# A change to a kernel

A Trainium2 kernel in Tile. Each change is traced through the code before it is run; then its result is given, and at the end why.

## The inputs

From the reference program:

~~~python
D_MODEL = 1024
BATCH = 1
SEQ = 256
DEPTH = 2
CHUNK = 64
Q_BLOCK = 128
HEAD_DIM = 64
H_SPARSE = 8
H_FOX = 8
H_IDX = 8
D_IDX = 64
TOPK_MAX = 256
ROPE_THETA = 500000.0
ROT_DIM = HEAD_DIM // 4
ROT_DIM_IDX = D_IDX // 4
D_FF = 2816
CONV_W = 3
N_BRANCH = 2
EPS = 1e-6
NEG_INF = -1e30
W_SPARSE = H_SPARSE * HEAD_DIM
W_FOX = H_FOX * HEAD_DIM
IN_SPLITS = (W_SPARSE, HEAD_DIM, HEAD_DIM, H_IDX * D_IDX, D_IDX, H_IDX,
             W_FOX, W_FOX, W_FOX, H_FOX, N_BRANCH * D_MODEL)
N_IN = W_SPARSE + 2 * HEAD_DIM + H_IDX * D_IDX + D_IDX + H_IDX + 3 * W_FOX + H_FOX + N_BRANCH * D_MODEL
N_BRANCH_2 = 5
BRANCH_W = D_MODEL // 4
HG_HEADS = 4
HG_DK = BRANCH_W // HG_HEADS
HG_CHUNK = 64
CONF_K = 31
SC_K = 3
AT_HEADS = 4
AT_KV_HEADS = 2
AT_HD = BRANCH_W // AT_HEADS
AT_BLOCK = 128
AT_WINDOW = 128
REL_BUCKETS = 32
REL_MAX_DIST = 128
MEM_LEN = 256
MEM_HEADS = 4
MEM_HD = BRANCH_W // MEM_HEADS
IN_WIDTH = sum(IN_COLS)
F32 = jnp.float32
_drawn_inputs = setup_inputs
def setup_inputs(seed=0):
    out = dict(first_inputs(seed))
    for name, value in second_inputs(seed + 1).items():
        if name != "x":
            out[name + "_2"] = value
    return out
def setup_inputs(seed=0):
    import zlib
    import numpy as np
    out = dict(_drawn_inputs(seed))
    spreads = {}
    factors = {'conf_dw_b_2': 10.362,
     'conf_ln_b_2': 18.98,
     'attn_sink_2': 39.475,
     'mem_norm_2': 8.0,
     'hg_lb_logits_2': 7.636,
     'hg_onorm_2': 4.532,
     'conf_ln_g_2': 7.125,
     'rel_bias_2': 4.856}
    for name, (base, spread) in spreads.items():
        noise = np.random.default_rng([zlib.crc32(name.encode()), seed]).standard_normal(out[name].shape)
        drawn = base * np.exp(spread * noise) if base else spread * noise
        out[name] = jnp.asarray(drawn.astype(out[name].dtype))
    for name, factor in factors.items():
        out[name] = (out[name] * factor).astype(out[name].dtype)
    return out
~~~

## The kernel

This version passes the check below. Parts that the changes do not touch are left out, as marked.

~~~python
import math
from contextlib import ExitStack
import numpy as np
import concourse.bass as bass
import concourse.tile as tile
from concourse import mybir
F32 = mybir.dt.float32
F32R = mybir.dt.float32r
BF = mybir.dt.bfloat16
I32 = mybir.dt.int32
U8 = mybir.dt.uint8
AF = mybir.ActivationFunctionType
OP = mybir.AluOpType
AX = mybir.AxisListType
P = 128
T = 256
KD = 8
HP = 300
# ... lines 19 to 27 left out
PACE_D = 3
EPS = 1e-6
# ... lines 30 to 49 left out
    def add(self, name, a):
        a = np.asarray(a)
        self.off[name] = self.n
        self.parts.append(a)
        self.n += a.shape[1]
# ... lines 55 to 94 left out
def host_arrays(inp):
# ... lines 96 to 123 left out
    hp = np.concatenate([np.arange(h * 64, h * 64 + 64) for h in (0, 2, 1, 3)])
    w2 = []
# ... lines 126 to 136 left out
        w2.append(_both(np.concatenate([d[n] for n in W2_ORDER], axis=1), 1024))
# ... lines 138 to 195 left out
def _param_offsets():
    c = _param_cols({k: np.zeros(s, np.float32) for k, s in _Shape.SHAPES.items()})
    return c.off, c.n
class Stream:
    RAW = 3
    SLOTS = 3
    def __init__(self, nc, pool):
        self.nc, self.pool = nc, pool
        self.items = []
        self.raw = {}
        self.hl = {}
# ... lines 207 to 211 left out
        self.nw_done = 0
    def add(self, ap):
        self.items.append(("w", ap, None))
        return len(self.items) - 1
# ... lines 216 to 223 stand in the diff
        return len(self.items) - 1
    def _dma(self):
        while self.dma_i < len(self.items) and self.dma_i < self.piece[0] + self.ahead:
            kind, ap, what = self.items[self.dma_i]
            if kind == "n":
                r = self.pool2.tile([P, 2048], F32, name="plain", bufs=2)
            elif kind == "g" and what[1]:
                r = self.pool2.tile([P, 2048], F32, name=what[1], bufs=5)
            else:
                r = self.pool.tile([P, 2048], F32, name="raw", bufs=self.RAW)
# ... lines 234 to 236 left out
    def _emit(self):
        i, j = self.piece
        if i >= len(self.items):
            return False
# ... lines 241 to 246 stand in the diff
        if kind in "wm" and j == 0:
# ... lines 248 to 266 stand in the diff
        self._dma()
        return True
    def pace(self, n=2):
        for _ in range(n):
            if not self._emit():
                break
    def need(self, i):
        while self.piece[0] <= i:
            assert self._emit(), f"stream item {i} is needed too early"
    def get(self, i):
        self.need(i)
# ... lines 278 to 284 stand in the diff
    PO, npc = _param_offsets()
    DB = dbg if dbg is not None else {}
    cst = es.enter_context(tc.tile_pool(name="cst", bufs=1))
    wp = es.enter_context(tc.tile_pool(name="wp", bufs=1))
    xp = es.enter_context(tc.tile_pool(name="xp", bufs=1))
    sm = es.enter_context(tc.tile_pool(name="sm", bufs=2))
    pp = es.enter_context(tc.tile_pool(name="pp", bufs=8, space=bass.MemoryType.PSUM))
    act, dve, pe = nc.scalar, nc.vector, nc.tensor
    def bank(name="ps"):
        return pp.tile([P, 512], F32, name=name, tag="ps")
    def dump(name, ap):
        if name in DB:
            nc.gpsimd.dma_start(DB[name], ap)
# ... lines 298 to 300 left out
    gm = tc.tile_pool(name="gm", bufs=1)
    gmp = gm.__enter__()
# ... lines 303 to 317 left out
    def pc(name, j=0, n=1):
        return pcol[:, PO[name] + j:PO[name] + j + n]
    mhalf = cst.tile([P, 8], F32, name="mhalf")
# ... lines 321 to 331 left out
    ws = Stream(nc, wp)
# ... lines 333 to 335 left out
    def gemv(l, it, tag=None):
        def fn(r, j):
            col = modc[l][:, 2 * it + j:2 * it + j + 1]
            v = r[:, j * 1024:(j + 1) * 1024]
            dve.scalar_tensor_tensor(v, v, 1.0, cb_box[0], op0=OP.mult, op1=OP.mult, accum_out=col)
# ... lines 341 to 348 left out
    def small_tables():
# ... lines 350 to 374 left out
        dump("cs16", cs16)
        dump("sn16", sn16)
    small_tables()
    S = {}
# ... lines 379 to 382 left out
    def stream_block1(l):
        order = []
        for i in W1_ORDER:
            order.append((("w1", l, i), a["w1"][l, i]))
        for i in range(4):
# ... lines 388 to 398 stand in the diff
        assert not todo
        assert not todo
        order = [(("wup", l, 0), a["wup"][l, 0]), (("wup", l, 1), a["wup"][l, 1]),
                 (("wup", l, 2), a["wup"][l, 2])]
        for i in range(3, NPAIR):
            order.append((("wup", l, i), a["wup"][l, i]))
            if i % 2 == 1:
                order.append((("wdn", l, (i - 3) // 2), a["wdn"][l, (i - 3) // 2]))
        order.append((("wdn", l, 10), a["wdn"][l, 10]))
        assert len(order) == 33
        todo = list(gffn[l])
        for n, (key, ap) in enumerate(order):
            S[key] = ws.add(ap)
# ... lines 412 to 422 stand in the diff
        for n in BR_ORDER:
            for i in range(4):
                S["wgate", l, n, i] = ws.add(a["wgate"][l, n, i])
                if i == 0:
                    S["wbr", l, n] = ws.add(a["wbr"][l, n])
        for i in range(4):
            S["wo2", l, i] = ws.add(a["wo2"][l, i])
# ... lines 430 to 438 stand in the diff
        pe.matmul(o, al, bh, start=False, stop=stop, skip_group_check=True)
    def split(h, lo, src):
        act.activation(h, src, AF.Copy)
        dve.tensor_tensor(lo, src, h.bitcast(F32), op=OP.subtract)
    def rstd(ss, n, scale, name, add=None):
        v = sm.tile([P, n], F32, name=name + "v")
        y = sm.tile([P, n], F32, name=name + "y")
        if add is None:
            dve.tensor_scalar(v, ss, scale, EPS, op0=OP.mult, op1=OP.add)
        else:
            dve.scalar_tensor_tensor(v, ss, scale, add, op0=OP.mult, op1=OP.add)
        nc.gpsimd.tensor_tensor(y, v, mhalf[:, 0:n], op=OP.pow)
        return y
    def bcast_tok(dst, y, c0=0):
        for t in range(2):
            pe.matmul(dst[:, t * P:(t + 1) * P], y[:, c0 + t:c0 + t + 1].to_broadcast([P, P]),
                      ident, start=(t == 0), stop=(t == 1), skip_group_check=True)
    class Stats:
        def __init__(self):
# ... lines 458 to 463 stand in the diff
                self.ps = bank("st")
            for t in range(2):
                pe.matmul(self.ps[:, n * t:n * t + n], sq[:, t * P:(t + 1) * P], ones[:, 0:1] if w is None else w,
# ... lines 467 to 477 stand in the diff
            else:
# ... lines 479 to 509 stand in the diff
        if form == "B":
            s = slice(i * P, (i + 1) * P)
            mm3(o, wh[:, k, s], wl[:, k, s], xh[:, k, :], xl[:, k, :], start, k == nk - 1)
        else:
            s = slice(i * P, (i + 1) * P)
            mm3(o, xh[:, k, s], xl[:, k, s], wh[:, k, :], wl[:, k, :], start, k == nk - 1)
    def views(key, nk=KD):
        wh, wl = ws.get(S[key])
        return (wh.rearrange("p (k c) -> p k c", k=nk), wl.rearrange("p (k c) -> p k c", k=nk))
    def half_steps(key, form, xs, evac):
        def half(i):
            def f():
                b = bank("mm")
                w = views(key)
                for k in range(KD):
                    grp_k(b[:, 0:T], form, w, xs, i, k, KD, k == 0)
                if i == 1:
                    ws.done(S[key])
# ... lines 528 to 531 left out
    def chunk_steps(key, form, xs, evac, pace=2):
        box = {}
        def half(i):
            def f():
                if i == 0:
                    box["ps"] = bank("mm").rearrange("p (i c) -> p i c", i=2)
                    box["w"] = views(key)
                for k in range(KD):
                    grp_k(box["ps"][:, i, :], form, box["w"], xs, i, k, KD, i == 0 and k == 0)
                if i == 1:
                    ws.done(S[key])
                    evac(box["ps"])
                ws.pace(pace)
            return f
        return [half(0), half(1)]
    late = []
    def chunk5(keys, xs, evac, t_first=False):
        box = {}
        def part(q, t):
            def f():
                if q == 0:
                    box[t] = bank("mm")
                wh, wl = views(keys[q], 4)
                ts = slice(t * P, (t + 1) * P)
                for k in range(4):
                    j = 4 * q + k
                    mm3(box[t], xs[0][:, j, ts], xs[1][:, j, ts], wh[:, k, :], wl[:, k, :], j == 0, j == 7)
                if t == 1:
                    ws.done(S[keys[q]])
                while late:
                    late.pop(0)()
                if q == 1:
                    evac(t, box[t])
                ws.pace()
            return f
        return [part(q, t) for t in range(2) for q in range(2)] if t_first else [
            part(q, t) for q in range(2) for t in range(2)]
    def kmajor5(keys, xs, evac):
        w = [views(k, 4) for k in keys]
        ps = [bank("mm") for _ in range(2)]
        for k in range(KD):
            for t in range(2):
                wh, wl = w[k // 4]
                ts = slice(t * P, (t + 1) * P)
                mm3(ps[t], xs[0][:, k, ts], xs[1][:, k, ts], wh[:, k % 4, :], wl[:, k % 4, :], k == 0, k == KD - 1)
        for t in range(2):
            ws.done(S[keys[t]])
            evac(t, ps[t])
            ws.pace()
    def kmajor(keys, forms, xs, evacs):
        w = [views(k) for k in keys]
        ps = [bank("mm").rearrange("p (i c) -> p i c", i=2) for _ in keys]
# ... lines 584 to 587 left out
        for n, key in enumerate(keys):
# ... lines 589 to 592 left out
    def run(steps, active, hps, per=1):
# ... lines 594 to 611 left out
    def softmax_T(pool, t, nk, logits, pT, sink=None, from_sbuf=False):
# ... lines 613 to 617 left out
        for j in range(2):
            b = bank("lg").rearrange("p (i c) -> p i c", i=2)
            bs.append(b)
            src = logits(j, b)
# ... lines 622 to 651 left out
        for kt in range(nk // P):
# ... lines 653 to 657 left out
            else:
                act.activation(pT[:, kt], b, AF.Copy)
        yield
    km = [cst.tile([P, 2, T], F32, name=f"km{l}") for l in range(2)]
    vm = [cst.tile([P, 2, T], F32, name=f"vm{l}") for l in range(2)]
    fg2 = cst.tile([P, KD, 2], F32, name="fg2")
    dve.memset(fg2[:, :, 0], 1.0)
    dve.tensor_tensor(fg2[:, :, 1], pc("fing", 0, 8), pc("fing", 0, 8), op=OP.mult)
    cb_box.append(cbp)
    hh = xp.tile([P, KD, T], F32R, name="hh")
    hl = xp.tile([P, KD, T], F32R, name="hl")
    H = (hh, hl)
    def norm_rs(st):
        y = rstd(st.ps[:, 0:2], 2, 1.0 / 1024, "rs")
# ... lines 672 to 686 stand in the diff
    ws.pace(1)
    nc.sync.dma_start(x, a["xt"])
    ws.ahead = 8
    ws.pace(3)
    xst = Stats()
    for k in range(KD):
        xst.square(x[:, k, :], k, gather=KD - 1)
    h0 = sp.tile([P, KD, T], F32, name="h0")
    rb0 = norm_rs(xst)
    for k in range(0, KD, 2):
        dve.tensor_tensor(h0[:, k:k + 2, :], x[:, k:k + 2, :], rb0[:, None, :].to_broadcast([P, 2, T]), op=OP.mult)
    A1 = sm.tile([P, KD], F32, name="A1")
    sh1 = sm.tile([P, KD], F32, name="msh")
    for k in range(0, KD, 2):
        ks = slice(k, k + 2)
        ws.need(g_items[0, k // 2])
        dve.tensor_tensor(A1[:, ks], modc[0][:, 8 + k:10 + k], pc("mod_b0", 8 + k, 2), op=OP.add)
        dve.scalar_tensor_tensor(A1[:, ks], A1[:, ks], 1.0, pc("n1g0", k, 2), op0=OP.add, op1=OP.mult)
        dve.tensor_tensor(sh1[:, ks], modc[0][:, ks], pc("mod_b0", k, 2), op=OP.add)
        for i in (k, k + 1):
            act.activation(h0[:, i, :], h0[:, i, :], AF.Identity, bias=sh1[:, i:i + 1], scale=A1[:, i:i + 1])
    for k in range(SPL):
        split(hh[:, k::SPL, :], hl[:, k::SPL, :], h0[:, k::SPL, :])
# ... lines 710 to 741 stand in the diff
        w = ws.get(S["w1", 0, k // 4])
        for t in range(2):
            pe.matmul(ps0[t], h0[:, k, t * P:(t + 1) * P], w[:, k % 4 * 512:(k % 4 + 1) * 512],
                      start=(k == 0), stop=(k == KD - 1), skip_group_check=True)
    for n in range(2):
        del ws.hl[S["w1", 0, n]]
    st_pool.__exit__(None, None, None)
    def lower_bounds():
        lbc = sm.tile([P, 8], F32, name="lbc")
        lmx = sm.tile([P, 4], F32, name="lmx")
        dve.tensor_tensor(lmx, pc("lb0", 0, 4), pc("lb1", 0, 4), op=OP.max)
        for l in range(2):
            dve.tensor_tensor(lbc[:, 4 * l:4 * l + 4], pc(f"lb{l}", 0, 4), lmx, op=OP.subtract)
# ... lines 755 to 796 left out
    def mixer(l):
        b1 = tc.tile_pool(name="b1", bufs=1)
        bp = b1.__enter__()
        at = tc.tile_pool(name="at", bufs=1)
# ... lines 801 to 845 left out
        def sparse():
# ... lines 847 to 850 left out
            for t in range(2):
# ... lines 852 to 874 left out
                for r in range(8):
                    src = sc if r == 0 else wk
# ... lines 877 to 956 left out
        def ev_to(dst, scale=1.0):
# ... lines 958 to 964 left out
        steps = []
# ... lines 966 to 997 left out
        def split_a():
# ... lines 999 to 1001 left out
            for q in "hl":
                t = ap_.tile([P, 2, 10, 64], F32R, name="oa" + q, tag="tk", bufs=2)
                oa.append(t.rearrange("p a b c -> p (a b c)")[:, 0:1024].rearrange("p (k t) -> p k t", k=4))
            for k in range(4):
                split(oa[0][:, k, :], oa[1][:, k, :], oab[0][:, k, :])
        steps.append(split_a)
        for q in range(2):
            for f in range(2):
                steps.append(branch(0, q, f, oa, lambda c: None))
        run(steps, active, HPS_M[l])
        for k in range(4):
            split(hh[:, k, :], hl[:, k, :], oab[1][:, k, :])
# ... lines 1014 to 1019 stand in the diff
        def merge(c):
            m = mg.tile([P, 2, T], F32, name="m", bufs=3)
            dve.tensor_tensor(m, gate[0][c], gate[1][c], op=OP.add)
            split(mh[:, 2 * c:2 * c + 2, :], ml[:, 2 * c:2 * c + 2, :], m)
# ... lines 1024 to 1026 left out
        dump(f"mh{l}", mh.bitcast(F32))
        g1 = mod_part(l, 2, "mg1")
        g1h = sm.tile([P, KD], F32, name="g1h")
        dve.tensor_scalar(g1h, g1, 0.5, None, op0=OP.mult)
        st = Stats()
        def ev_half(c):
            def f(i, ps):
                k = 2 * c + i
                with tc.high_priority(HP):
                    dve.scalar_tensor_tensor(x[:, k, :], ps, g1h[:, k:k + 1], x[:, k, :], op0=OP.mult, op1=OP.add)
                    st.square(x[:, k, :], k, gather=KD - 1)
            return f
        def ev_out(c):
            def f(ps):
                for i in range(2):
                    ev_half(c)(i, ps[:, i, :])
# ... lines 1043 to 1057 stand in the diff
            nc.scalar.dma_start(cb_box[0], row_bcast(a["c"], 1024))
        sc2 = mod_part(l, 4, "msc")
# ... lines 1060 to 1066 stand in the diff
                      skip_group_check=True)
        Z = {}
        def ev_up(j):
            def f(ps):
                o = fp.tile([P, 2, T], F32, name="cv", bufs=3)
                for i in range(2):
                    c = i * NPAIR + j
                    act.activation(o[:, i, :], ps[:, i, :], AF.Identity, bias=pc(f"cb{l}", c), scale=pc(f"cw{l}_2", c))
                for i in range(2):
                    c = i * NPAIR + j
                    dve.scalar_tensor_tensor(o[:, i, 1:T], ps[:, i, 0:T - 1], pc(f"cw{l}_1", c), o[:, i, 1:T],
                                             op0=OP.mult, op1=OP.add)
                    dve.scalar_tensor_tensor(o[:, i, 2:T], ps[:, i, 0:T - 2], pc(f"cw{l}_0", c), o[:, i, 2:T],
                                             op0=OP.mult, op1=OP.add)
                s = fp.tile([P, T], F32, name="si", bufs=3)
# ... lines 1082 to 1088 left out
        def down(i):
            def f():
                wh, wl = views(("wdn", l, i), 2)
                zh, zl = Z.pop(i)
                for n in range(KD):
                    for k in range(2):
                        mm3(acc[n // 2][:, n % 2, :], wh[:, k, n * P:(n + 1) * P], wl[:, k, n * P:(n + 1) * P],
                            zh[:, k, :], zl[:, k, :], False, i == 10 and k == 1)
                ws.done(S["wdn", l, i])
                if i < 10:
                    ws.pace(PACE_D)
            return f
        steps = []
        kmajor([("wup", l, 0), ("wup", l, 1)], "BB", H, [ev_up(0), ev_up(1)])
        active = []
        if l == 0:
            bb = tc.tile_pool(name="bb", bufs=1)
            pb = position_bias(bb.__enter__())
            next(pb)
        steps += chunk_steps(("wup", l, 2), "B", H, ev_up(2))
        for j in range(3, NPAIR):
            steps += chunk_steps(("wup", l, j), "B", H, ev_up(j))
            if j % 2 == 1:
# ... lines 1112 to 1140 stand in the diff
        if l == 1:
            gm.__exit__(None, None, None)
            b2c = tc.tile_pool(name="b2c", bufs=1)
            cp = b2c.__enter__()
            hgc = cp.tile([P, 2, 9, P], F32R, name="hgc")
            hgm = cp.tile([P, 7, P], U8, name="hgm")
            bias = [cp.tile([P, 4, T], F32, name=f"bias{t}") for t in range(2)]
            ld = tc.tile_pool(name="ld", bufs=1)
            lp = ld.__enter__()
            for t in range(2):
                nc.scalar.dma_start(bias[t], bass.AP(tensor=scr.tensor, offset=scr.offset + 255 - P * t,
                                                     ap=[[511, P], [P * 512, 4], [1, T]]))
            hgf = lp.tile([P, 2, 9, P], F32, name="hgf")
            nc.scalar.dma_start(hgf, a["hgc"])
            act.activation(hgc, hgf, AF.Copy)
            hgmf = lp.tile([P, 7, P], F32, name="hgmf")
# ... lines 1157 to 1165 stand in the diff
    dump("bias0", bias[0])
# ... lines 1167 to 1191 stand in the diff
        aq = bp.tile([P, 2, T], F32, name="aq")
        mq = bp.tile([P, 2, T], F32, name="mq")
        aktk = bp.tile([P, 2, P], F32, name="aktk")
        av = bp.tile([P, 2, P], F32, name="av")
# ... lines 1196 to 1199 left out
        hgp = tc.tile_pool(name="hg", bufs=1)
        hp = hgp.__enter__()
        fs = hp.tile([P, 2, 2, T], F32, name="fs", tag="hgA", bufs=3)
# ... lines 1203 to 1212 stand in the diff
                dve.scalar_tensor_tensor(sz[n], sz[n], 1.0, ps, op0=OP.add, op1=OP.mult)
                if n == "s":
                    dve.scalar_tensor_tensor(sz[n], sz[n], 0.5, sc, op0=OP.mult, op1=OP.mult)
# ... lines 1216 to 1224 stand in the diff
            dve.memset(u[:, :, 0:15], 0.0)
            dve.memset(u[:, :, T + 15:T + 30], 0.0)
            dve.scalar_tensor_tensor(u[:, :, 15:T + 15], t, 1.0, ca, op0=OP.add, op1=OP.mult)
            active.append(conv())
        def ev_sv(ps):
# ... lines 1230 to 1232 left out
            for ft in range(2):
                dve.tensor_scalar(sc[:, ft, :], cv[:, ft, 0:T], pc(f"scw{l}", ft), None, op0=OP.mult)
                for k in (1, 2):
                    dve.scalar_tensor_tensor(sc[:, ft, :], cv[:, ft, k:k + T], pc(f"scw{l}", 2 * k + ft),
# ... lines 1237 to 1239 left out
        def hgrn():
            lbo = sm.tile([P, 4], F32, name="lbo")
# ... lines 1242 to 1253 left out
            kk = hp.tile([P, 2, 2, T], F32, name="kk", tag="hgA", bufs=3)
            dve.tensor_scalar(kk, fs, -1.0, 1.0, op0=OP.mult, op1=OP.add)
            dve.tensor_scalar(fs, fs, 2.0 ** -63, None, op0=OP.max)
            act.activation(fs, fs, AF.Ln)
            gh = hp.tile([P, 2, 2, T], F32R, name="gh", tag="hgA", bufs=3)
            act.activation(gh, fs, AF.Copy)
            yield
            kT = [hp.tile([P, 2, T], F32, name=f"kT{d}") for d in range(2)]
            for d in range(2):
                b = bank("tr").rearrange("p (f c) -> p f c", f=2)
# ... lines 1264 to 1266 left out
                act.activation(kT[d], b, AF.Copy)
            gl_ = hp.tile([P, 2, 2, T], F32R, name="gl", tag="hgA", bufs=3)
            dve.tensor_tensor(gl_, fs, gh.bitcast(F32), op=OP.subtract)
            ks = hp.tile([P, 2, T], F32, name="ks", tag="QK", bufs=4)
# ... lines 1271 to 1277 stand in the diff
                    t = 1 - s if cross else s
                    for ft in range(2):
                        for par in range(2):
                            r = slice(64 * par, 64 * par + 64)
                            pe.matmul(b[par][:, 2 * s + ft, :], kt[r, ft, s * P:(s + 1) * P],
                                      qt[r, ft, t * P:(t + 1) * P], start=True, stop=True, skip_group_check=True)
                return b
            for par, b in enumerate(scores(ks, hq, False)):
# ... lines 1286 to 1292 stand in the diff
                        for t in range(2):
                            o = b[:, t * T:(t + 1) * T]
                            if grp < 3:
                                cols = [hgc[:, d, 2 * grp:2 * grp + 2, :]]
                            elif t == 0:
# ... lines 1298 to 1303 left out
                        act.activation(E[:, d, :, ft, :, :].rearrange("p l t c -> p t l c"),
                                       b.rearrange("p (t l c) -> p t l c", t=2, l=2), AF.Exp)
                yield
                for li in range(2):
                    lev = 2 * grp + li
                    h = HG_LEVELS[lev]
                    Q = hp.tile([P, 2, T], F32, name="Q", tag="QK", bufs=4)
# ... lines 1311 to 1315 left out
                    def ev(d):
                        return E[:, d, li].rearrange("p f t c -> p (f t c)")
# ... lines 1318 to 1348 left out
            rb = bank("rb").rearrange("p (f c) -> p f c", f=2)
# ... lines 1350 to 1362 left out
        H2 = (hh, hl)
# ... lines 1364 to 1425 left out
        def conformer(pool):
# ... lines 1427 to 1435 left out
            st = Stats()
            for ft in range(2):
                st.add(q[:, ft, :], ft == 1)
            y = rstd(st.ps[:, 0:2], 2, 1.0 / 256, "rs")
            yield
            rb = bank("rb")
            bcast_tok(rb[:, 0:T], y)
            for ft in range(2):
                dve.scalar_tensor_tensor(c[:, ft, :], c[:, ft, :], pc(f"lng{l}", ft), rb[:, 0:T], op0=OP.mult,
                                         op1=OP.mult)
                dve.tensor_scalar(c[:, ft, :], c[:, ft, :], pc(f"lnb{l}", ft), None, op0=OP.add)
            act.activation(q, c, AF.Tanh, scale=0.5)
# ... lines 1448 to 1450 left out
            dump(f"yc{l}", sz["c"])
            yield
        keys = {n: ("w2", l, i) for n, i in W2I.items()}
        evs = {"hq": ("B", ev_to(hq)), "aq": ("B", ev_to(aq, 0.125)), "mq": ("B", ev_to(mq, 0.125)),
# ... lines 1455 to 1463 stand in the diff
            steps += chunk_steps(keys[n], evs[n][0], H2, evs[n][1])
        run(steps, active, HPS_W[l], R_HG[l])
        dve.scalar_tensor_tensor(sz["h"], sz["h"], 0.5, hg_box[0], op0=OP.mult, op1=OP.mult)
        dump(f"yh{l}", sz["h"])
        hgp.__exit__(None, None, None)
        ap2 = tc.tile_pool(name="at2", bufs=1)
        ap_ = ap2.__enter__()
        m = ap_.tile([P, 2, 1024], F32, name="m")
        ap3 = tc.tile_pool(name="at3", bufs=1)
        ap3_ = ap3.__enter__()
# ... lines 1474 to 1482 left out
        def branch_steps(pos, n):
            box = {}
            def begin():
                if n in (3, 4):
# ... lines 1487 to 1492 stand in the diff
                    mp_ = mp.__enter__()
                    mm_box.extend([mp, mp_.tile([P, KD, T], F32R, name="mh"), mp_.tile([P, KD, T], F32R, name="ml")])
                    gb = mp_.tile([P, 1024], F32, name="gb")
                    nc.scalar.dma_start(gb, row_bcast(a["npost"][l:l + 1], 1024))
                    xt = x_tok
                    if l == 0:
                        xt = mp_.tile([P, 2, 1024], F32, name="xt")
                        for t in range(2):
                            for q in range(2):
                                b = bank("tr")
                                for j in range(4):
                                    pe.transpose(b[:, j * P:(j + 1) * P], x[:, 4 * q + j, t * P:(t + 1) * P], ident)
                                act.activation(xt[:, t, q * 512:(q + 1) * 512], b, AF.Copy)
# ... lines 1506 to 1510 left out
            def after(i):
                def f(t, ps):
# ... lines 1513 to 1520 left out
                    mm = m[:, t, s]
# ... lines 1522 to 1526 left out
                    if pos == 4:
                        def turn():
                            mh, ml = mm_box[1:3]
# ... lines 1530 to 1548 left out
        steps = []
        for pos, n in enumerate(BR_ORDER):
# ... lines 1551 to 1553 left out
        mp, mh, ml, xt, gb = mm_box
        rt = m
        ss = sm.tile([P, 2, 2], F32, name="sso", bufs=1)
# ... lines 1557 to 1559 left out
        def ev_t(c, t, ps):
# ... lines 1561 to 1566 left out
            with tc.high_priority(HP):
                dve.tensor_tensor(s2[:, 0, t:t + 1], ss[:, t, 0:1], ss[:, t, 1:2], op=OP.add)
                y = rstd(s2[:, 0, t:t + 1], 1, 1.0 / 1024, "ro")
                for h, hs in enumerate(halves):
                    o = rt if l == 1 else x_tok
                    dve.scalar_tensor_tensor(o[:, t, hs], rt[:, t, hs], y, xt[:, t, hs], op0=OP.mult, op1=OP.add)
                    if l == 1:
                        nc.sync.dma_start(out[t, :, hs], o[:, t, hs])
                    else:
                        act.activation(rt[:, t, hs], o[:, t, hs], AF.Square, accum_out=sx[:, t, h:h + 1])
                if l == 0:
                    dve.tensor_tensor(s2[:, 1, t:t + 1], sx[:, t, 0:1], sx[:, t, 1:2], op=OP.add)
                    y = rstd(s2[:, 1, t:t + 1], 1, 1.0 / 1024, "rp")
                    for hs in halves:
                        act.activation(rt[:, t, hs], x_tok[:, t, hs], AF.Copy, scale=y)
        for c in range(2):
            for s in chunk5([("wo2", l, 2 * c), ("wo2", l, 2 * c + 1)], (mh, ml), lambda t, ps, c=c: ev_t(c, t, ps),
# ... lines 1584 to 1590 stand in the diff
                    for k in range(KD):
                        pe.transpose(bs[k // 2][:, k % 2, t * P:(t + 1) * P], rt[:, t, k * P:(k + 1) * P], ident)
                for k in range(KD):
                    g, b = pc("npre1", k), bs[k // 2][:, k % 2, :]
                    act.activation(hh[:, k, :], b, AF.Copy, scale=g)
                    dve.scalar_tensor_tensor(hl[:, k, :], b, g, hh[:, k, :].bitcast(F32), op0=OP.mult, op1=OP.subtract)
        mp.__exit__(None, None, None)
        ap2.__exit__(None, None, None)
        lpool.__exit__(None, None, None)
    for l in range(2):
        layer2(l, st)
        if stop == f"b2{l}":
            break
    b2c.__exit__(None, None, None)
    es.close()
def _launch_args(nc, arrays):
    return {k: nc.dram_tensor("in_" + k, v.shape, mybir.dt.from_np(v.dtype), kind="ExternalInput").ap()
            for k, v in arrays.items()}
# ... lines 1609 to 1619 left out
~~~

## The check

Each version is built for the chip and then run in the instruction-level simulator with its race detector on. The run must end, and the outputs must be finite and agree with the reference within bounds. A version can fail by a data race, a semaphore race, a deadlock, NaN or inf, wrong values, a read of memory that it has not written, or a refusal by the build. The simulator fills memory that was never written with NaN and refuses most reads of bytes that still belong to an earlier tile. Tile gives a tile its slot at its first write; tiles of one tag take their slots in the order in which the code first writes them, while other ready work may be reordered; a deadlock over slots is found when the kernel is built.

## Change 1, to the kernel above

~~~diff
--- before.py
+++ after.py
@@ -216,8 +216,8 @@
     def add_n(self, ap):
         self.items.append(("n", ap, None))
         return len(self.items) - 1
-    def add_m(self, ap, fn):
-        self.items.append(("m", ap, fn))
+    def add_m(self, ap, fn, home=None):
+        self.items.append(("m" if home is None else "h", ap, (fn, home)))
         return len(self.items) - 1
     def add_g(self, ap, fn, tag=None):
         self.items.append(("g", ap, (fn, tag)))
@@ -241,6 +241,8 @@
         kind, _, fn = self.items[i]
         if kind in "wm" and j == 0 and self.nw_started - self.nw_done >= self.SLOTS:
             return False
+        if kind == "h" and not fn[1]:
+            return False
         self._dma()
         r = self.raw[i]
         nc = self.nc
@@ -248,19 +250,21 @@
             self.nw_started += 1
             self.hl[i] = (self.pool.tile([P, 2048], F32R, name="wh", bufs=self.SLOTS),
                           self.pool.tile([P, 2048], F32R, name="wl", bufs=self.SLOTS))
+        if kind == "h" and j == 0:
+            self.hl[i] = tuple(fn[1][0].tile([P, 2048], F32R, name="mem" + q) for q in "hl")
         if kind == "w":
             h, lo = self.hl[i]
             s = slice(j * 1024, (j + 1) * 1024)
             nc.scalar.activation(h[:, s], r[:, s], AF.Copy)
             nc.vector.tensor_tensor(lo[:, s], r[:, s], h[:, s].bitcast(F32), op=OP.subtract)
-        elif kind == "m":
-            fn(r, *self.hl[i], j)
+        elif kind in "mh":
+            fn[0](r, *self.hl[i], j)
         elif kind == "g":
             fn[0](r, j)
         else:
             self.hl[i] = r
         j += 1
-        if j == {"w": 2, "g": 2, "n": 1, "m": 4}[kind]:
+        if j == {"w": 2, "g": 2, "n": 1, "m": 4, "h": 4}[kind]:
             del self.raw[i]
             i, j = i + 1, 0
         self.piece = (i, j)
@@ -278,7 +282,7 @@
         return self.hl[i]
     def done(self, i):
         del self.hl[i]
-        self.nw_done += 1
+        self.nw_done += self.items[i][0] != "h"
 def build(tc, a, out, dbg=None, stop=None):
     nc = tc.nc
     es = ExitStack()
@@ -388,11 +392,16 @@
             order.append((("wab", l, i), a["wab"][l, i]))
         for i in range(4):
             order.append((("wo1", l, i), a["wo1"][l, i]))
+        if l == 0:
+            order += [(("mem", 0), None), (("wmem", 0), a["wmem"][0, 0])]
         todo = list(gl[l])
         for n, (key, ap) in enumerate(order):
             if l == 0 and n < 3:
                 for it in START_G[n]:
                     gemv(0, it, "gst")
+            if key[0] == "mem":
+                stream_mem(0)
+                continue
             S[key] = ws.add_n(ap) if l == 0 and n < 2 else ws.add(ap)
             if n >= G_FROM[l] and todo:
                 gemv(*todo.pop(0))
@@ -412,11 +421,10 @@
             if n >= GF_FROM[l] and n % 2 == 0 and todo:
                 gemv(*todo.pop(0))
         assert not todo
-    def stream_mem(l):
-        S["mem", l] = ws.add_m(a["memt"].rearrange("p k t -> p (k t)"),
-                               lambda r, h, lo, j: mem_split(l, r, h, lo, j))
-        for i in range(2):
-            S["wmem", l, i] = ws.add(a["wmem"][l, i])
+    homes = [[], []]
+    def stream_mem(n):
+        S["mem", n] = ws.add_m(a["memt"].rearrange("p k t -> p (k t)"),
+                               lambda r, h, lo, j: mem_split(n, r, h, lo, j), homes[n] if n < 2 else None)
     def stream_block2(l):
         for i in range(17):
             S["w2", l, i] = ws.add(a["w2"][l, i])
@@ -430,9 +438,14 @@
     BR_ORDER = (2, 0, 3, 4, 1)
     for l in range(2):
         stream_block1(l)
-    for l in range(2):
-        stream_mem(l)
-        stream_block2(l)
+        if l == 0:
+            stream_mem(1)
+            S["wmem", 1] = ws.add(a["wmem"][0, 1])
+    stream_block2(0)
+    stream_mem(2)
+    for n in (2, 3):
+        S["wmem", n] = ws.add(a["wmem"][1, n - 2])
+    stream_block2(1)
     def mm3(o, ah, al, bh, bl, start, stop):
         pe.matmul(o, ah, bh, start=start, stop=False, skip_group_check=True)
         pe.matmul(o, ah, bl, start=False, stop=False, skip_group_check=True)
@@ -458,6 +471,7 @@
             self.ps = None
             self.first = True
             self.acc = None
+            self.pool = sm
         def add(self, sq, stop, w=None):
             n = 1 if w is None else 2
             if self.ps is None:
@@ -467,11 +481,11 @@
                           start=self.first, stop=stop, skip_group_check=True)
                 self.first = False
         def square(self, src, k, scale=None, w=None, gather=0):
-            q = sm.tile([P, T], F32, name="sq", bufs=3)
+            q = self.pool.tile([P, T], F32, name="sq", bufs=3)
             self.last = act.activation(q, src, AF.Square, **({} if scale is None else {"scale": scale}))
             if k < gather:
                 if k == 0:
-                    self.acc = sm.tile([P, T], F32, name="sqa", bufs=1)
+                    self.acc = self.pool.tile([P, T], F32, name="sqa", bufs=1)
                     self.head = q
                 else:
                     dve.tensor_tensor(self.acc, self.head if k == 1 else self.acc, q, op=OP.add)
@@ -479,31 +493,35 @@
                 if k == gather and gather:
                     self.add(self.acc, False)
                 self.add(q, k == KD - 1, w)
-    def norm_apply(hh, hl, src, A, B, rsb):
+    def norm_apply(hh, hl, src, A, B, rsb, room=None):
         tmp = {}
-        nf = tc.tile_pool(name="nf", bufs=1)
-        pool = nf.__enter__()
+        ends = [None, None]
+        if room is None:
+            nf = tc.tile_pool(name="nf", bufs=1)
+            pool = nf.__enter__()
         def first(k):
-            h = pool.tile([P, T], F32, name="hf", bufs=3)
+            h = pool.tile([P, T], F32, name="hf", bufs=3) if room is None else room()
             tmp[k] = h
             dve.scalar_tensor_tensor(h, src[:, k, :], A[:, k:k + 1], rsb, op0=OP.mult, op1=OP.mult)
             if B is None:
-                act.activation(hh[:, k, :], h, AF.Copy)
+                ends[0] = act.activation(hh[:, k, :], h, AF.Copy)
             else:
-                act.activation(hh[:, k, :], h, AF.Identity, bias=B[:, k:k + 1])
+                ends[0] = act.activation(hh[:, k, :], h, AF.Identity, bias=B[:, k:k + 1])
         def second(k):
             h = tmp.pop(k)
             if B is None:
-                dve.tensor_tensor(hl[:, k, :], h, hh[:, k, :].bitcast(F32), op=OP.subtract)
+                ends[1] = dve.tensor_tensor(hl[:, k, :], h, hh[:, k, :].bitcast(F32), op=OP.subtract)
             else:
-                dve.scalar_tensor_tensor(hl[:, k, :], h, B[:, k:k + 1], hh[:, k, :].bitcast(F32),
-                                         op0=OP.add, op1=OP.subtract)
+                ends[1] = dve.scalar_tensor_tensor(hl[:, k, :], h, B[:, k:k + 1], hh[:, k, :].bitcast(F32),
+                                                   op0=OP.add, op1=OP.subtract)
         for k in range(KD):
             first(k)
             if k:
                 second(k - 1)
         second(KD - 1)
-        nf.__exit__(None, None, None)
+        if room is None:
+            nf.__exit__(None, None, None)
+        return ends
     def grp_k(o, form, w, xs, i, k, nk, start):
         wh, wl = w
         xh, xl = xs
@@ -672,15 +690,18 @@
         rb = bank("rb")
         bcast_tok(rb[:, 0:T], y)
         return rb[:, 0:T]
-    def norm_from(st, A, B):
+    def norm_from(st, A, B, ev=None):
         with tc.high_priority(HP):
-            norm_apply(hh, hl, x, A, B, norm_rs(st))
-    def norm1(l, st):
+            ends = norm_apply(hh, hl, x, A, B, norm_rs(st))
+        if ev is not None:
+            with tc.issue_after(ends[0].ins), tc.issue_after(ends[1].ins):
+                ev()
+    def norm1(l, st, ev=None):
         sc1 = mod_part(l, 1, "msc")
         A1 = sm.tile([P, KD], F32, name="A1")
         dve.scalar_tensor_tensor(A1, sc1, 1.0, pc(f"n1g{l}", 0, 8), op0=OP.add, op1=OP.mult)
         sh1 = mod_part(l, 0, "msh")
-        norm_from(st, A1, sh1)
+        norm_from(st, A1, sh1, ev)
     st_pool = tc.tile_pool(name="start", bufs=1)
     sp = st_pool.__enter__()
     ws.pool2, ws.ahead = sp, 1
@@ -710,32 +731,40 @@
     ws.ahead = ws.RAW
     mrs = cst.tile([P, 2], F32, name="mrs")
     mem_st = Stats()
-    def mem_split(l, r, h, lo, j):
+    def mem_split(n, r, h, lo, j):
         for k in (2 * j, 2 * j + 1):
-            g = pc(f"memn{l}", k)
+            g = pc(f"memn{n // 2}", k)
             s = slice(k * T, (k + 1) * T)
             act.activation(h[:, s], r[:, s], AF.Copy, scale=g)
-            if l == 0:
+            if n == 0:
+                mem_st.pool = homes[0][0]
                 mem_st.square(r[:, s], k, gather=KD - 1)
             dve.scalar_tensor_tensor(lo[:, s], r[:, s], g, h[:, s].bitcast(F32), op0=OP.mult, op1=OP.subtract)
-        if l == 0 and j == 3:
+        if n == 0 and j == 3:
             dve.tensor_copy(mrs, rstd(mem_st.ps[:, 0:2], 2, 1.0 / 1024, "rs"))
-    def mem_kv(l, pace=2):
-        xs = views(("mem", l))
-        def ev_k(ps):
-            act.activation(km[l], ps, AF.Copy)
-            b = bank("rb")
-            bcast_tok(b[:, 0:T], mrs)
-            dve.tensor_tensor(km[l], km[l], b[:, None, 0:T].to_broadcast([P, 2, T]), op=OP.mult)
-        def ev_v(ps):
-            for t in range(2):
-                act.activation(vm[l][:, t, :], ps[:, t, :], AF.Copy, scale=mrs[:, t:t + 1])
-        for s in (chunk_steps(("wmem", l, 0), "B", xs, ev_k, pace)
-                  + chunk_steps(("wmem", l, 1), "A", xs, ev_v, pace)):
-            s()
-        ws.done(S["mem", l])
-        dump(f"km{l}", km[l])
-        dump(f"vm{l}", vm[l])
+    def mem_mm(n, item=None):
+        l = n // 2
+        xs = views(("mem", n if item is None else item))
+        w = views(("wmem", n))
+        ps = bank("mm").rearrange("p (i c) -> p i c", i=2)
+        for i in range(2):
+            for k in range(KD):
+                grp_k(ps[:, i, :], "BA"[n % 2], w, xs, i, k, KD, i == 0 and k == 0)
+        ws.done(S["wmem", n])
+        if n != 2:
+            ws.done(S["mem", n if item is None else item])
+        def ev():
+            if n % 2:
+                for t in range(2):
+                    act.activation(vm[l][:, t, :], ps[:, t, :], AF.Copy, scale=mrs[:, t:t + 1])
+                dump(f"vm{l}", vm[l])
+            else:
+                act.activation(km[l], ps, AF.Copy)
+                b = bank("rb")
+                bcast_tok(b[:, 0:T], mrs)
+                dve.tensor_tensor(km[l], km[l], b[:, None, 0:T].to_broadcast([P, 2, T]), op=OP.mult)
+                dump(f"km{l}", km[l])
+        return ev
     lbk = cst.tile([P, 2, 4], F32, name="lbk")
     ps0 = [bank("mm") for _ in range(2)]
     for k in range(KD):
@@ -1014,6 +1043,8 @@
         at.__exit__(None, None, None)
         mp = tc.tile_pool(name="mg", bufs=1)
         mg = mp.__enter__()
+        if l == 0:
+            homes[0].append(mg)
         mh = mg.tile([P, KD, T], F32R, name="mh")
         ml = mg.tile([P, KD, T], F32R, name="ml")
         ob = (hh, hl)
@@ -1043,15 +1074,20 @@
             return f
         kmajor([("wo1", l, 0), ("wo1", l, 1)], "BB", (mh, ml), [ev_out(0), ev_out(1)])
         for c in range(2, 4):
+            if l == 0 and c == 3:
+                ws.need(S["wmem", 0])
             for s in half_steps(("wo1", l, c), "B", (mh, ml), ev_half(c)):
                 s()
+        ev = mem_mm(0) if l == 0 else None
         dump(f"xm{l}", x)
         mp.__exit__(None, None, None)
         b1.__exit__(None, None, None)
-        return st
-    def ffn(l, st, last):
+        return st, ev
+    def ffn(l, st, ev):
         fpool = tc.tile_pool(name="ffn", bufs=1)
         fp = fpool.__enter__()
+        if l == 0:
+            homes[1].append(fp)
         if l == 1:
             lower_bounds()
             cb_box[0] = fp.tile([P, 1024], F32, name="cbp1")
@@ -1060,7 +1096,7 @@
         A2 = sm.tile([P, KD], F32, name="A1")
         dve.scalar_tensor_tensor(A2, sc2, 1.0, pc(f"n2g{l}", 0, 8), op0=OP.add, op1=OP.mult)
         sh2 = mod_part(l, 3, "msh")
-        norm_from(st, A2, sh2)
+        norm_from(st, A2, sh2, ev)
         acc = [bank("acc").rearrange("p (i c) -> p i c", i=2) for _ in range(4)]
         for b in acc:
             pe.matmul(b.rearrange("p i (a c) -> p (i a) c", c=P), zbf, zbf[:, None, :].to_broadcast([P, 4, P]), start=True, stop=False,
@@ -1112,29 +1148,31 @@
                 steps.append(down((j - 3) // 2))
             if l == 0 and j == 4:
                 steps.append(lambda: active.append(pb))
+        steps.append(lambda: ws.need(S["wmem", 1] if l == 0 else S["w2", 0, 1]))
         steps.append(down(10))
         run(steps, active, HPS_F[l])
         if l == 0:
             bb.__exit__(None, None, None)
-        else:
-            mem_kv(0, 0)
         g2 = mod_part(l, 5, "mg1")
+        def upd(k):
+            return dve.scalar_tensor_tensor(x[:, k, :], acc[k // 2][:, k % 2, :], g2[:, k:k + 1], x[:, k, :],
+                                            op0=OP.mult, op1=OP.add)
+        if l == 1:
+            fpool.__exit__(None, None, None)
+            return upd, None
         st = Stats()
         with tc.high_priority(HP):
             for k in range(KD):
-                upd = dve.scalar_tensor_tensor(x[:, k, :], acc[k // 2][:, k % 2, :], g2[:, k:k + 1], x[:, k, :],
-                                               op0=OP.mult, op1=OP.add)
-                if last:
-                    st.square(x[:, k, :], k, w=fg2[:, k, :])
-                else:
-                    st.square(x[:, k, :], k, gather=4)
-        with tc.issue_after(upd.ins), tc.issue_after(st.last.ins):
-            ws.pace(PACE_D)
+                u = upd(k)
+                st.square(x[:, k, :], k, gather=4)
+        with tc.issue_after(u.ins), tc.issue_after(st.last.ins):
+            ev = mem_mm(1)
+            ws.pace(4)
         dump(f"xf{l}", x)
         fpool.__exit__(None, None, None)
-        return st
+        return st, ev
     for l in range(2):
-        st = mixer(l)
+        st, ev = mixer(l)
         if stop == f"mix{l}":
             es.close()
             return
@@ -1157,9 +1195,9 @@
             nc.scalar.dma_start(hgmf, a["hgm"])
             dve.tensor_copy(hgm, hgmf)
             ld.__exit__(None, None, None)
-        st = ffn(l, st, l == 1)
+        st, ev = ffn(l, st, ev)
         if l == 0:
-            norm1(1, st)
+            norm1(1, st, ev)
         if stop == f"ffn{l}":
             es.close()
             return
@@ -1167,25 +1205,7 @@
     dump("bias1", bias[1])
     W2I = {n: i for i, n in enumerate(W2_ORDER)}
     x_tok = x.rearrange("p (t a) c -> p t (a c)", t=2)
-    def layer2(l, st):
-        if l == 0:
-            A = sm.tile([P, KD], F32, name="A1")
-            dve.tensor_tensor(A, pc("fing", 0, 8), pc("npre0", 0, 8), op=OP.mult)
-            with tc.high_priority(HP):
-                ss = sm.tile([P, 2, 2], F32, name="ss4")
-                dve.tensor_copy(ss, st.ps[:, 0:4].rearrange("p (t n) -> p n t", n=2))
-                v1 = sm.tile([P, 2], F32, name="v1")
-                dve.tensor_scalar(v1, ss[:, 0, :], EPS / 1024, EPS * EPS, op0=OP.mult, op1=OP.add)
-                y12 = rstd(ss[:, 1, :], 2, 1.0 / 1024, "rt", add=v1)
-                rb = bank("rb")
-                bcast_tok(rb[:, 0:T], y12)
-                y1 = rstd(ss[:, 0, :], 2, 1.0 / 1024, "rs")
-                rb1 = bank("rb")
-                bcast_tok(rb1[:, 0:T], y1)
-                norm_apply(hh, hl, x, A, None, rb[:, 0:T])
-            for k in range(KD):
-                dve.scalar_tensor_tensor(x[:, k, :], x[:, k, :], pc("fing", k), rb1[:, 0:T], op0=OP.mult,
-                                         op1=OP.mult)
+    def layer2(l, upd):
         lpool = tc.tile_pool(name="b2", bufs=1)
         bp = lpool.__enter__()
         sz = {n: bp.tile([P, 2, T], F32, name="sz" + n) for n in ("h", "c", "s", "a", "m")}
@@ -1203,10 +1223,46 @@
         hv = hp.tile([P, 2, T], F32, name="hv")
         hq = hp.tile([P, 2, T], F32, name="hq")
         active = []
+        HU, rsc = H, [{}, {}]
+        if l == 0:
+            A = sm.tile([P, KD], F32, name="A1")
+            dve.tensor_tensor(A, pc("fing", 0, 8), pc("npre0", 0, 8), op=OP.mult)
+            HU = tuple(hp.tile([P, KD, T], F32R, name="hu" + q, tag=g) for q, g in (("h", "E"), ("l", "ST")))
+            st = Stats()
+            with tc.high_priority(HP):
+                for k in range(KD):
+                    upd(k)
+                    if k % 2 == 0:
+                        q = hp.tile([P, 2, T], F32, name="qx", tag="QK", bufs=4)
+                    act.activation(HU[0][:, k, :], x[:, k, :], AF.Copy, scale=A[:, k:k + 1])
+                    act.activation(q[:, k % 2, :], x[:, k, :], AF.Square)
+                    dve.scalar_tensor_tensor(HU[1][:, k, :], x[:, k, :], A[:, k:k + 1], HU[0][:, k, :].bitcast(F32),
+                                             op0=OP.mult, op1=OP.subtract)
+                    st.add(q[:, k % 2, :], k == KD - 1, fg2[:, k, :])
+                dump("xf1", x)
+                ss = sm.tile([P, 2, 2], F32, name="ss4")
+                dve.tensor_copy(ss, st.ps[:, 0:4].rearrange("p (t n) -> p n t", n=2))
+                v1 = sm.tile([P, 2], F32, name="v1")
+                dve.tensor_scalar(v1, ss[:, 0, :], EPS / 1024, EPS * EPS, op0=OP.mult, op1=OP.add)
+                y12 = rstd(ss[:, 1, :], 2, 1.0 / 1024, "rt", add=v1)
+                y1 = sm.tile([P, 2], F32, name="y1", bufs=1)
+                dve.tensor_scalar(v1, ss[:, 0, :], 1.0 / 1024, EPS, op0=OP.mult, op1=OP.add)
+                nc.gpsimd.tensor_tensor(y1, v1, mhalf[:, 0:2], op=OP.pow)
+            rsc = [{"scale": y12[:, t:t + 1]} for t in range(2)]
+        def norm_b2():
+            rb = bank("rb")
+            bcast_tok(rb[:, 0:T], y12)
+            norm_apply(hh, hl, x, A, None, rb[:, 0:T],
+                       lambda: hp.tile([P, 2, T], F32, name="hf2", tag="QK", bufs=4)[:, 0, :])
+        def norm_x():
+            rb = bank("rb")
+            bcast_tok(rb[:, 0:T], y1)
+            for k in range(KD):
+                dve.scalar_tensor_tensor(x[:, k, :], x[:, k, :], pc("fing", k), rb[:, 0:T], op0=OP.mult, op1=OP.mult)
         def ev_to(dst, scale=1.0):
             return lambda ps: act.activation(dst, ps, AF.Copy, scale=scale)
         def ev_f(t, ps):
-            act.activation(fs[:, :, t, :], ps.rearrange("p (d c) -> p d c", d=2), AF.Sigmoid)
+            act.activation(fs[:, :, t, :], ps.rearrange("p (d c) -> p d c", d=2), AF.Sigmoid, **rsc[t])
         def ev_z(n):
             def f(ps):
                 act.activation(sz[n], ps, AF.Tanh, scale=0.5)
@@ -1216,9 +1272,9 @@
                     dump(f"ys{l}", sz[n])
             return f
         def ev_hi(t, ps):
-            act.activation(hv[:, t, :], ps[:, 0:T], AF.Copy)
-            act.activation(aktk[:, t, :], ps[:, T:T + P], AF.Copy)
-            act.activation(av[:, t, :], ps[:, T + P:2 * T], AF.Copy)
+            act.activation(hv[:, t, :], ps[:, 0:T], AF.Copy, **rsc[t])
+            act.activation(aktk[:, t, :], ps[:, T:T + P], AF.Copy, **rsc[t])
+            act.activation(av[:, t, :], ps[:, T + P:2 * T], AF.Copy, **rsc[t])
         def ev_cb(ps):
             t = bp.tile([P, 2, T], F32, name="tt", tag="tt")
             act.activation(t, ps, AF.Tanh, scale=0.5)
@@ -1271,7 +1327,8 @@
             dve.tensor_tensor(ks, kT[0], kT[1], op=OP.add)
             yield
             yield
-            ST = [hp.tile([P, 2, 4, P], F32, name=f"ST{x_}") for x_ in range(2)]
+            ST = hp.tile([P, 2, 2, 4, P], F32, name="STs", tag="ST")
+            ST = [ST[:, 0], ST[:, 1]]
             def scores(kt, qt, cross):
                 b = [bank("S").rearrange("p (h c) -> p h c", h=4) for _ in range(2)]
                 for s in range(2):
@@ -1286,7 +1343,7 @@
                 act.activation(ST[0][:, par], b, AF.Copy)
             yield
             for grp in range(4):
-                E = hp.tile([P, 2, 2, 2, 2, P], F32, name="E", bufs=1)
+                E = hp.tile([P, 2, 2, 2, 2, P], F32, name="E", tag="E")
                 for d in range(2):
                     for ft in range(2):
                         b = bank("ex")
@@ -1455,9 +1512,11 @@
                "ca": ("B", ev_to(ca, 0.5)), "cb": ("B", ev_cb), "sc": ("B", ev_to(sc)), "sv": ("B", ev_sv),
                "sb": ("B", ev_sb), "sz": ("B", ev_z("s")), "az": ("B", ev_z("a")), "mz": ("B", ev_z("m")),
                "cz": ("B", ev_z("c")), "hz": ("B", ev_z("h"))}
-        kmajor5([keys["hf_f"], keys["hf_b"]], H2, ev_f)
+        kmajor5([keys["hf_f"], keys["hf_b"]], HU, ev_f)
+        if l == 0:
+            norm_b2()
         steps = []
-        steps += chunk5([keys["hi"], keys["akv"]], H2, ev_hi)
+        steps += chunk5([keys["hi"], keys["akv"]], HU, ev_hi)
         steps += chunk_steps(keys["hq"], "B", H2, evs["hq"][1])
         steps.append(lambda: active.append(hgrn()))
         for n in W2_ORDER[5:]:
@@ -1487,6 +1546,8 @@
                     finish(gens["at"])
                 if n == 1:
                     finish(gens["cf"])
+                if pos == 1 and l == 0:
+                    norm_x()
                 if pos == 4:
                     ap3.__exit__(None, None, None)
                     mp = tc.tile_pool(name="mh2", bufs=1)
@@ -1584,7 +1645,11 @@
                             t_first=(c == 0)):
                 s()
         if l == 0:
-            mem_kv(1)
+            for n in (2, 3):
+                ev = mem_mm(n, 2)
+                ws.pace()
+                ev()
+                ws.pace()
             with tc.high_priority(HP):
                 bs = [bank("tr").rearrange("p (i c) -> p i c", i=2) for _ in range(4)]
                 for t in range(2):
~~~

### Trace

1. Hunks in order.
- `add_m` gains `home`, and a new item kind "h" takes no wh/wl slot. `_emit` gates "h" on a non-empty home list, allocates `memh`/`meml` there (8 KiB each per partition) and gives it 4 pieces. `done` skips the slot count for "h".
- Stream order: mem 0 and wmem 0 follow wo1 of layer 0; mem 1 and wmem 1 follow block1(0); mem 2 and wmem 2, 3 follow block2(0).
- `Stats.pool`; `norm_apply` gains `room` and returns `ends`; `norm_from`/`norm1` gain `ev`.
- `mem_split(n)`; `mem_kv` becomes `mem_mm(n, item)`, which returns its evacuation.
- `mixer`/`ffn` publish homes, add early `need` calls and return pairs. `ffn(1)` returns `upd`.
- `layer2(0)` does the x update, sums and unnormalised split `HU` in tags "E" and "ST". `rsc` scales the evacuations, then `norm_b2` and `norm_x`. ST becomes one tile.

2. Item kinds. `homes[n]` starts as `[]`, and `"m" if home is None else "h"` makes items 0 and 1 "h"; item 2 gets None, hence "m". In `_dma`, `what[1]` is tested only under `kind == "g"`, so "h" takes a `raw` tile [P,2048]. memt is 8·256 = 2048 columns, so it fits. Pieces j=0..3 cover k = 0,1 … 6,7, then "h": 4 advances the item.

3. Does a gated "h" item trip `assert self._emit()`? Item mem 0 stands after wo1 3. Every need before `homes[0].append(mg)` is for an earlier weight, and `pace` merely breaks on False. The call `ws.need(S["wmem", 0])` comes at c == 3, after the append. Item mem 1 stands after wdn 10, and `homes[1].append(fp)` heads `ffn(0)`. Each gate is open in time.

4. Wh/wl slots, three of them. At c == 3, wo1 3 and wmem 0 are open: 2. Before `down(10)` in layer 0: wdn 10, wmem 1 and, begun by the pace in `down(9)`, w1 0 of layer 1: 3. In layer 1, wdn 10, w2 0 and w2 1 are open: on starting w2 1 the difference is 2, below 3, so `_emit` goes on. At the end of layer2(0), mem 2, wmem 2 and wmem 3 make 3. `mem_mm(2, 2)` calls done on wmem 2 and keeps mem 2 because of `if n != 2`; `mem_mm(3, 2)` closes mem 2, which counts as kind "m". Starts and dones balance. For "h", neither `nw_started` nor `nw_done` moves.

5. The enumeration in `stream_block1(0)`: `continue` for the mem key skips one gemv opportunity, while the added wmem entry supplies one. The list otherwise keeps its indices, so `todo` still empties.

6. Memory mathematics. n=0: `pc("memn0")`, squares, and `mrs` written at j == 3. n=1 rereads memt with the same gain; n=2 uses memn1. wmem indices: 0 → [0,0], 1 → [0,1], 2 → [1,0], 3 → [1,1]. Form `"BA"[n % 2]` gives K in B and V in A, as the old pair did. `mrs` is first read by the evacuation of n=0, after its writer. `mem_st.square` now draws sq and sqa from mg. All eight squares run within the one item, and `need` completes it before `mp.__exit__`. Nothing touches that pool afterwards through `mem_st`.

7. Lifetime of `memh`/`meml`: `mem_mm(0)` runs its matmuls before `mp.__exit__`, and `mem_mm(1)` before `fpool.__exit__`. The evacuations read only a PSUM bank, `mrs` and the cst tiles, so a closed pool is not read.

8. Can the delayed `ev` lock the banks? At its point the live banks are st, the memory mm and the norm's rb, then one rb in `ev`. The four acc banks come after. At the end of `ffn(0)`: 4 acc, st, mm, rb = 7 of 8, and acc is freed by `upd`. `issue_after(ends[...])` puts ACT and DVE work after the norm, and the norm waits on nothing from `ev`. No cycle.

9. `upd` after `fpool.__exit__`: it reads acc (pool pp), g2 (from `mod_part`, "mg1") and x. Its operands are one PSUM tensor, one SBUF tensor and a [P,1] scalar, legal on VectorE: the Trainium skill's PSUM page allows at most one PSUM tensor input. The lines of `mod_part` are left out; the printed calls pass only an sm-style name.

10. `HU` sizes: 8·256·4 = 8192 B. E: 2·2·2·2·128·4 = 8192 B. STs: 2·2·4·128·4 = 8192 B, against two former tiles of 4096. No growth in hp. Slot order: `HU` is first written before `hgrn` is even appended, and its last readers are the hi/akv chunk, which precedes `active.append(hgrn())` in steps. So ST and E wait only on earlier work.

11. QK tag, 4 slots of 2 KiB: qx takes 4 tiles (k = 0,2,4,6), hf2 takes 8, then ks and Q. Each qx is written in both halves and read by its own `st.add`; each hf2 half 0 is written by `first` and released after `second`. `second(k-1)` follows `first(k)`, so two hf2 are alive at once.

12. Is deferring the normalisation correct? kmajor5 and chunk5 put tokens on partitions: `ps[t]` holds tokens t·128+p. `y12[:, t:t+1]` is one value per token, so sigmoid(scale·ps) and the scaled copies equal the old result. Every B-form step of w2 uses `H2` = (hh, hl), which `norm_b2` fills before those steps.

13. v1 is overwritten for y1 after `rstd(..., add=v1)` has read it; Tile orders that write after the read. The old y1 was pow(ss/1024 + EPS, −0.5), and the new pair computes the same. `norm_b2` needs raw x and `norm_x` comes later, in `begin` at pos 1, before x is transposed into `xt` at pos 4. x is thus scaled exactly once.

14. Statistics: `st.add(q, k == 7, fg2[:, k, :])` writes columns 2t, 2t+1 with one start, the same layout that `ss` rearranges. st, two mm and rb beside four draining acc make 8 banks; `upd` frees acc without needing any later bank.

15. Layer 1: `HU = H`, `rsc = [{}, {}]`, `upd` unused; `mixer(1)` returns ev None and `norm_from` skips it. The names resolve.

16. Space: mg gains about 20 KiB and fp 16 KiB in layer 0. The pools beside them are partly left out, so no total can be formed. `run` and its HPS tables, which see one more step in `ffn`, are left out too.

17. Weighing: no fault was found on the printed lines. The riskiest new access is `HU` sharing slots with E and ST; it is closed by the hi/akv steps standing before `active.append(hgrn())`. The remaining doubt is SBUF space in layer 0. The forecast is a pass.

Verdict before the run: it passes the check (chance of passing: 84 in 100).

### Result

The version passed the check.

## Why change 1 passed

A near version deadlocked:

~~~text
DeadlockException: Deadlock detected!
Tile sq_2205 (needed by I-2206, InstActivation from kernel.py::484) is waiting for a slot of tag 'sq' (without tag= or offset=, a tile's tag is its name) of pool 'sm' (bufs=3); all of that tag's slots are held by sq_2190, sq_2195, sq_2200.
Tile sqa_2192 (needed by I-2197, InstTensorTensor from kernel.py::490) is waiting for a slot of tag 'sqa' (without tag= or offset=, a tile's tag is its name) of pool 'sm' (bufs=1); all of that tag's slots are held by sqa_2166.
[cut]
~~~

From that version to this one:

~~~diff
--- before.py
+++ after.py
@@ -472,4 +472,5 @@
             self.first = True
             self.acc = None
+            self.pool = sm
         def add(self, sq, stop, w=None):
             n = 1 if w is None else 2
@@ -481,9 +482,9 @@
                 self.first = False
         def square(self, src, k, scale=None, w=None, gather=0):
-            q = sm.tile([P, T], F32, name="sq", bufs=3)
+            q = self.pool.tile([P, T], F32, name="sq", bufs=3)
             self.last = act.activation(q, src, AF.Square, **({} if scale is None else {"scale": scale}))
             if k < gather:
                 if k == 0:
-                    self.acc = sm.tile([P, T], F32, name="sqa", bufs=1)
+                    self.acc = self.pool.tile([P, T], F32, name="sqa", bufs=1)
                     self.head = q
                 else:
@@ -737,4 +738,5 @@
             act.activation(h[:, s], r[:, s], AF.Copy, scale=g)
             if n == 0:
+                mem_st.pool = homes[0][0]
                 mem_st.square(r[:, s], k, gather=KD - 1)
             dve.scalar_tensor_tensor(lo[:, s], r[:, s], g, h[:, s].bitcast(F32), op0=OP.mult, op1=OP.subtract)
~~~

The change moves the layer-0 memory item into `mixer(0)`. `ws.need(S["wmem", 0])` at `c == 3` forces all eight memory squares to be issued in code before `ev_half(3)`, and `ws.pace` can issue some of them earlier. Even at that latest point the mixer's `st` has squared only k = 0 to 5, so its running sum in `sqa` still awaits k = 6 and its read at k = 7. Two gathered sums are therefore open at once.

`mem_st.pool = homes[0][0]`, with `self.pool.tile` in `square`, gives the memory sum its own `sq` and `sqa` tags in mg. `mem_st` then waits for no slot held by `st`.

The near version drew both from `sm`. Its message shows `sqa_2192` waiting in a tensor_tensor for the one slot held by `sqa_2166`. The ids fit memory squares k = 0, 1, 2 in `sq_2190`, `sq_2195`, `sq_2200`, with `sq_2205` as k = 3; `sqa_2166` is the mixer's, the only other gathered sum in `sm` begun so shortly before. Tiles and instructions appear to share one numbering, and the 24 steps from `sqa_2166` to `sq_2190`, which also hold the mixer's k = 1 to 3, cannot hold the 24 matmuls of the first half of `c == 2`, so these first memory squares were issued before the mixer's k = 4, ahead of the `need` at `c == 3`. The adds that would free those `sq` tiles need `sqa_2192`. The mixer's remaining squares, up to k = 7, after which `sqa_2166` is freed, need `sq` slots that come later in code order.

The deciding rule, that a tag's tiles get slots in the order of first writes in the code, comes from the section on the check; the message shows the waits.

The trace in hindsight. The forecast rested on a broad survey, and step 6 came nearest the cause: it notes that `mem_st.square` now draws sq and sqa from mg and that eight squares finish within the item. It does not ask why the pool had to differ, though the mixer's `st` is still unfinished when the item is issued, with at least k = 6 and 7 to come. Step 17 names the `HU` slots as the riskiest access, which is not where the near version broke. Step 16's 20 KiB recounts: 16 for `memh` and `meml`, 3 for sq, 1 for sqa. Steps 9 and 16 rested on left-out lines (`mod_part`, the neighbouring pools, `run`); the pass settles the space, bank and gate doubts for this build and simulation. Chip behaviour is not run.

To carry over. When a change moves one gathered sum into the middle of another that uses the same pool tags, check whether the inner sum must finish before the outer one can release its single accumulator slot.
